# Tail of the Vector engine program: finishing the last output row tiles after the slot loop

A Trainium2 kernel in raw Bass, reviewed for correctness before it was run.

## The reference

~~~python
import math
import jax, jax.numpy as jnp
from jax import lax
import numpy as np
D_MODEL = 1024
BATCH = 1
SEQ = 512
DEPTH = 1
DIFF_HEADS = 4
DIFF_QK_DIM = 64
DIFF_V_DIM = 2 * DIFF_QK_DIM
DIFF_WIDTH = DIFF_HEADS * DIFF_V_DIM
MOBA_HEADS = 8
MOBA_HEAD_DIM = 64
MOBA_WIDTH = MOBA_HEADS * MOBA_HEAD_DIM
MOBA_BLOCK = 256
MOBA_TOPK = 3
MOBA_Q_CHUNK = 16
MIX_WIDTH = DIFF_WIDTH + MOBA_WIDTH
IN_WIDTH = 4 * DIFF_WIDTH + 4 * MOBA_WIDTH
N_BUCKETS = 32
MAX_DISTANCE = 128
N_BIAS_HEADS = DIFF_HEADS + MOBA_HEADS
Q_BLOCK = 128
NORM_EPS = 1e-6
SUBLN_EPS = 1e-5
NEG = -1e30
kernel_name = "hymba_diff_moba_hybrid"
def rmsnorm(x, g, eps=NORM_EPS):
    xf = x.astype(jnp.float32)
    ms = jnp.mean(xf * xf, axis=-1, keepdims=True)
    return (xf * lax.rsqrt(ms + eps) * g.astype(jnp.float32)).astype(x.dtype)
def rel_bucket(dist):
    n = jnp.maximum(dist, 0)
    max_exact = N_BUCKETS // 2
    nf = jnp.maximum(n, 1).astype(jnp.float32)
    large = max_exact + (jnp.log(nf / max_exact) / math.log(MAX_DISTANCE / max_exact)
                         * (N_BUCKETS - max_exact)).astype(jnp.int32)
    large = jnp.minimum(large, N_BUCKETS - 1)
    return jnp.where(n < max_exact, n, large)
def diff_attention(q, k, v, lam, lambda_init, subln_g, bias_tab):
    B, H, S = q.shape[0], q.shape[1], q.shape[2]
    scale = DIFF_QK_DIM ** -0.5
    nqb = S // Q_BLOCK
    q_blocks = jnp.moveaxis(q.reshape(B, H, nqb, Q_BLOCK, 2, DIFF_QK_DIM), 2, 0)
    k_pos = jnp.arange(S)
    def one_block(args):
        qb, blk = args
        q_pos = blk * Q_BLOCK + jnp.arange(Q_BLOCK)
        dist = q_pos[:, None] - k_pos[None, :]
        bias = jnp.moveaxis(bias_tab[rel_bucket(dist)], -1, 0)
        logits = jnp.einsum('bhqcd,bhkcd->bhcqk', qb, k).astype(jnp.float32) * scale
        logits = logits + bias[None, :, None].astype(jnp.float32)
        logits = jnp.where(dist >= 0, logits, -jnp.inf)
        p = jax.nn.softmax(logits, axis=-1)
        w = p[:, :, 0] - lam * p[:, :, 1]
        return jnp.einsum('bhqk,bhkd->bhqd', w.astype(v.dtype), v)
    out = lax.map(one_block, (q_blocks, jnp.arange(nqb)))
    out = jnp.moveaxis(out, 0, 2).reshape(B, H, S, DIFF_V_DIM)
    return rmsnorm(out, subln_g, SUBLN_EPS) * (1.0 - lambda_init)
def moba_attention(q, k, v, bias_tab):
    B, H, S, D = q.shape
    scale = D ** -0.5
    nb = -(-S // MOBA_BLOCK)
    pad = nb * MOBA_BLOCK - S
    kp = jnp.pad(k, ((0, 0), (0, 0), (0, pad), (0, 0)))
    vp = jnp.pad(v, ((0, 0), (0, 0), (0, pad), (0, 0)))
    kb = kp.reshape(B, H, nb, MOBA_BLOCK, D)
    vb = vp.reshape(B, H, nb, MOBA_BLOCK, D)
    k_mean = jnp.mean(kb.astype(jnp.float32), axis=3)
    top = max(1, min(MOBA_TOPK, nb - 1))
    bias_flat = bias_tab.T.reshape(-1)
    head_off = (jnp.arange(H) * N_BUCKETS)[None, :, None, None, None]
    nc = S // MOBA_Q_CHUNK
    q_chunks = jnp.moveaxis(q.reshape(B, H, nc, MOBA_Q_CHUNK, D), 2, 0)
    gather_blocks = jax.vmap(jax.vmap(lambda blocks, idx: blocks[idx]))
    blk_off = jnp.arange(MOBA_BLOCK)
    def one_chunk(args):
        qb, ci = args
        t0 = ci * MOBA_Q_CHUNK
        q_pos = t0 + jnp.arange(MOBA_Q_CHUNK)
        cur = t0 // MOBA_BLOCK
        gate = jnp.einsum('bhqd,bhnd->bhqn', qb.astype(jnp.float32), k_mean)
        gate = jnp.where(jnp.arange(nb) < cur, gate, NEG)
        _, idx = lax.top_k(gate, top)
        valid = idx < cur
        k_sel = gather_blocks(kb, idx)
        v_sel = gather_blocks(vb, idx)
        k_sel_pos = idx[..., None] * MOBA_BLOCK + blk_off
        s_sel = jnp.einsum('bhqd,bhqtkd->bhqtk', qb, k_sel).astype(jnp.float32) * scale
        dist_sel = q_pos[:, None, None] - k_sel_pos
        s_sel = s_sel + bias_flat[head_off + rel_bucket(dist_sel)].astype(jnp.float32)
        s_sel = jnp.where(valid[..., None], s_sel, -jnp.inf)
        s_sel = s_sel.reshape(B, H, MOBA_Q_CHUNK, top * MOBA_BLOCK)
        k_own = lax.dynamic_slice_in_dim(kb, cur, 1, axis=2)[:, :, 0]
        v_own = lax.dynamic_slice_in_dim(vb, cur, 1, axis=2)[:, :, 0]
        dist_own = q_pos[:, None] - (cur * MOBA_BLOCK + blk_off)[None, :]
        bias_own = jnp.moveaxis(bias_tab[rel_bucket(dist_own)], -1, 0)
        s_own = jnp.einsum('bhqd,bhkd->bhqk', qb, k_own).astype(jnp.float32) * scale
        s_own = s_own + bias_own[None].astype(jnp.float32)
        s_own = jnp.where(dist_own >= 0, s_own, -jnp.inf)
        p = jax.nn.softmax(jnp.concatenate([s_sel, s_own], axis=-1), axis=-1)
        p_sel = p[..., :top * MOBA_BLOCK].reshape(B, H, MOBA_Q_CHUNK, top, MOBA_BLOCK)
        p_own = p[..., top * MOBA_BLOCK:]
        return (jnp.einsum('bhqtk,bhqtkd->bhqd', p_sel.astype(v.dtype), v_sel)
                + jnp.einsum('bhqk,bhkd->bhqd', p_own.astype(v.dtype), v_own))
    out = lax.map(one_chunk, (q_chunks, jnp.arange(nc)))
    return jnp.moveaxis(out, 0, 2).reshape(B, H, S, D)
def setup_inputs(seed: int = 0) -> dict:
    key = jax.random.key(seed)
    ks = jax.random.split(key, 8)
    x = jax.random.normal(ks[0], (BATCH, SEQ, D_MODEL), jnp.float32)
    norm_pre_g = 1.0 + 0.02 * jax.random.normal(ks[1], (DEPTH, D_MODEL), jnp.float32)
    w_in = jax.random.normal(ks[2], (DEPTH, D_MODEL, IN_WIDTH), jnp.float32) * D_MODEL ** -0.5
    diff_lambda = 0.1 * jax.random.normal(ks[3], (DEPTH, 4, DIFF_QK_DIM), jnp.float32)
    diff_subln_g = 1.0 + 0.02 * jax.random.normal(ks[4], (DEPTH, DIFF_V_DIM), jnp.float32)
    w_out = jax.random.normal(ks[5], (DEPTH, MIX_WIDTH, D_MODEL), jnp.float32) * MIX_WIDTH ** -0.5
    norm_post_g = 1.0 + 0.02 * jax.random.normal(ks[6], (DEPTH, D_MODEL), jnp.float32)
    rel_bias = 0.2 * jax.random.normal(ks[7], (N_BUCKETS, N_BIAS_HEADS), jnp.float32)
    return {"x": x, "norm_pre_g": norm_pre_g, "w_in": w_in, "diff_lambda": diff_lambda,
            "diff_subln_g": diff_subln_g, "w_out": w_out, "norm_post_g": norm_post_g,
            "rel_bias": rel_bias}
def reference(x, norm_pre_g, w_in, diff_lambda, diff_subln_g, w_out, norm_post_g, rel_bias):
    B, S, _ = x.shape
    splits = [DIFF_WIDTH, 2 * DIFF_WIDTH, 3 * DIFF_WIDTH, 4 * DIFF_WIDTH,
              4 * DIFF_WIDTH + MOBA_WIDTH, 4 * DIFF_WIDTH + 2 * MOBA_WIDTH,
              4 * DIFF_WIDTH + 3 * MOBA_WIDTH]
    bias_diff = rel_bias[:, :DIFF_HEADS]
    bias_moba = rel_bias[:, DIFF_HEADS:]
    for layer in range(DEPTH):
        h = rmsnorm(x, norm_pre_g[layer])
        u = jnp.einsum('bsd,de->bse', h, w_in[layer])
        dq, dk, dv, dg, mq, mk, mv, mg = jnp.split(u, splits, axis=-1)
        lambda_init = 0.8 - 0.6 * math.exp(-0.3 * layer)
        lp = diff_lambda[layer].astype(jnp.float32)
        lam = jnp.exp(jnp.sum(lp[0] * lp[1])) - jnp.exp(jnp.sum(lp[2] * lp[3])) + lambda_init
        to_qk = lambda t: jnp.transpose(t.reshape(B, S, DIFF_HEADS, 2, DIFF_QK_DIM), (0, 2, 1, 3, 4))
        dvh = jnp.transpose(dv.reshape(B, S, DIFF_HEADS, DIFF_V_DIM), (0, 2, 1, 3))
        a_out = diff_attention(to_qk(dq), to_qk(dk), dvh, lam, lambda_init,
                               diff_subln_g[layer], bias_diff)
        a_out = jnp.transpose(a_out, (0, 2, 1, 3)).reshape(B, S, DIFF_WIDTH) * jax.nn.silu(dg)
        to_h = lambda t: jnp.transpose(t.reshape(B, S, MOBA_HEADS, MOBA_HEAD_DIM), (0, 2, 1, 3))
        b_out = moba_attention(to_h(mq), to_h(mk), to_h(mv), bias_moba)
        b_out = jnp.transpose(b_out, (0, 2, 1, 3)).reshape(B, S, MOBA_WIDTH) * jax.nn.silu(mg)
        y = jnp.einsum('bse,ed->bsd', jnp.concatenate([a_out, b_out], axis=-1), w_out[layer])
        x = x + rmsnorm(y, norm_post_g[layer])
    return x
_drawn_inputs = setup_inputs
def setup_inputs(seed=0):
    import zlib
    import numpy as np
    out = dict(_drawn_inputs(seed))
    spreads = {}
    factors = {'diff_lambda': 8.0, 'diff_subln_g': 4.119, 'norm_post_g': 3.88}
    for name, (base, spread) in spreads.items():
        noise = np.random.default_rng([zlib.crc32(name.encode()), seed]).standard_normal(out[name].shape)
        drawn = base * np.exp(spread * noise) if base else spread * noise
        out[name] = __import__('jax').numpy.asarray(drawn.astype(out[name].dtype))
    for name, factor in factors.items():
        out[name] = (out[name] * factor).astype(out[name].dtype)
    return out
~~~

## The kernel before

This version passed the check below.

Parts that the change does not touch are left out, as marked.

~~~python
import math
from contextlib import ExitStack
import concourse.bass as bass
from concourse import mybir
def bass_hymba_diff_moba_layer(
    nc: bass.Bass,
    x: bass.AP,
    norm_pre_g: bass.AP,
    w_in: bass.AP,
    diff_lambda: bass.AP,
    diff_subln_g: bass.AP,
    w_out: bass.AP,
    norm_post_g: bass.AP,
    rel_bias: bass.AP,
    out: bass.AP,
):
    fp32 = mybir.dt.float32
    fp16 = mybir.dt.float16
    ALU = mybir.AluOpType
    ACT = mybir.ActivationFunctionType
    P = 128
    SEQ, DM = x.shape[1], x.shape[2]
    TILES = SEQ // P
    KT = DM // P
    WIDTH = SEQ
    DH = 64
    CHUNKS = WIDTH // P
    DIFF_HEADS = 4
    HEADS = rel_bias.shape[1]
    BUCKETS = rel_bias.shape[0]
    MAX_DISTANCE = 128
    NORM_EPS, SUBLN_EPS = 1e-6, 1e-5
    LAMBDA_INIT = 0.8 - 0.6 * math.exp(-0.3 * 0)
    MASKED = -3e38
    W_SCALE = 64.0
    Q_SCALE = DH ** -0.5 / W_SCALE
    U_SCALE = 1.0 / W_SCALE
    ROOT_MEAN = DM ** -0.5
    GATE_SCALE = 2.0 * W_SCALE
    D = WIDTH
    GROUPS = [("v", 0, 2 * D), ("q", 0, 0), ("k", 0, D), ("q", 1, 4 * D), ("k", 1, 5 * D), ("v", 1, 6 * D),
              ("g", 1, 7 * D), ("g", 0, 3 * D)]
    GROUP = {(kind, region): g for g, (kind, region, _) in enumerate(GROUPS)}
    IN_UNITS = len(GROUPS) * TILES
    Y_UNITS = 2 * TILES
    UNITS = IN_UNITS + Y_UNITS
    QUARTERS = 4 * (len(GROUPS) + 2)
    FIRST = [("v", 0, t) for t in range(TILES)] + [("q", 0, 0), ("q", 0, 1), ("k", 0, 0)]
    ORDER = FIRST + [("k", 0, 1), ("q", 0, 2), ("q", 0, 3), ("k", 0, 2), ("k", 0, 3)]
# ... lines 50 to 52 left out
    UNIT = {name: u for u, name in enumerate(ORDER)}
    FIRST_UNITS = len(FIRST)
# ... lines 55 to 57 left out
    LAST_OF_GROUP = [max(u for u in range(UNITS) if unit_of(u)[3] == g) for g in range(len(GROUPS) + 2)]
    STEPS = [(0, t, c) for c in range(CHUNKS) for t in (3, 0, 2, 1)]
    STEPS += [(1, t, c) for t in range(TILES) for c in range(CHUNKS)]
    NSTEP = len(STEPS)
    SLOTS = NSTEP + 2
    HALF = NSTEP // 2
    MORE = [j for j in range(HALF) if j % 2 == 0] + [20, 22] + list(range(24, 32))
    shares = [(2, 2) if j in MORE else (2, 1) for j in range(SLOTS)]
    quarters = iter((u, q) for u in range(FIRST_UNITS, UNITS) for q in range(4))
    FILL = [tuple([next(quarters) for _ in range(n)] for n in share) for share in shares]
    FILL_END = [[u for part in FILL[j] for u, q in part if q == 3] for j in range(SLOTS)]
    WARM_UP = (8, 2, 8)
    XRES_SLOT = {29 + t: t for t in range(TILES)}
    STORE_SLOT = {32: 0, 33: 1}
    LAST_UNIT = UNITS - 1
    FILL_LAST = [uq for uq in quarters if uq[0] < LAST_UNIT]
    FILL_LAST.sort(key=lambda uq: (uq[0] == LAST_UNIT - 1) * (1 + uq[1] // 2))
    HALF_COLS = [slice(0, WIDTH // 2), slice(WIDTH // 2, WIDTH)]
    LAST_UNITS = [u for u, q in FILL_LAST if q == 3]
    SPLIT_AT_UNIT = [[4], [5, 6], [7, 8], [9, 10], [11], [12], [13]]
    SPLIT_SLOTS = [0, 1] + list(range(4, 12)) + list(range(13, 29))
    SPLIT_IN_SLOT = [[14 + n for n, slot in enumerate(SPLIT_SLOTS) if slot == j] for j in range(SLOTS)]
    TURN_ORDER = [(t, half) for t in range(TILES) for half in range(2)]
    TURN_SLOT = {26: [(0, 0), (0, 1)], 27: [(1, 0), (1, 1)], 31: [(2, 0), (2, 1)], 33: [(3, 0)]}
    POST_SLOT = {(r, n): r * HALF + 4 * n + 5 for r in range(2) for n in range(4)}
    X_PARTS = [2] + [1] * (TILES - 1)
# ... lines 84 to 95 left out
    ROW = SEQ + P
    bias_rows = nc.dram_tensor("bias_rows", (HEADS, ROW), fp32, kind="Internal")
# ... lines 98 to 107 left out
    with ctx:
        def sb(name, shape, dt=fp32):
            return ctx.enter_context(nc.sbuf_tensor(name, shape, dt))
        def sem(name):
            return ctx.enter_context(nc.semaphore(name))
# ... lines 113 to 165 left out
        unit_ps = ctx.enter_context(nc.psum_tensor("unit_ps", [P, 2, 512], fp32))
        score_ps = ctx.enter_context(nc.psum_tensor("score_ps", [P, 4, 512], fp32))
        o_ps = ctx.enter_context(nc.psum_tensor("o_ps", [P, 2, 512], fp32))
# ... lines 169 to 643 left out
        def _(dve):
            def split(n):
                g, k = n // 4, 2 * (n % 4)
                dve.wait_ge(split_hi, n + 1)
                src = stage[:, n % 4, :].rearrange("p (k n) -> p k n", k=2)
                if g < len(GROUPS):
                    nc.vector.scalar_tensor_tensor(w_lo[:, g % 3, k, :], src[:, 0, :], g_cols[:, k:k + 1],
                                                   w_hi[:, g % 3, k, :], ALU.mult, ALU.subtract)
                    nc.vector.scalar_tensor_tensor(w_lo[:, g % 3, k + 1, :], src[:, 1, :],
                                                   g_cols[:, k + 1:k + 2], w_hi[:, g % 3, k + 1, :], ALU.mult,
                                                   ALU.subtract).then_inc(split_lo, 1)
                else:
                    nc.vector.scalar_tensor_tensor(w_lo[:, g % 3, k:k + 2, :], src, W_SCALE,
                                                   w_hi[:, g % 3, k:k + 2, :], ALU.mult,
                                                   ALU.subtract).then_inc(split_lo, 1)
            def unit(u):
                kind, r, i, g = unit_of(u)
                src = unit_ps[:, u % 2, :]
                if kind == "y":
                    dve.wait_ge(y_squared, u - IN_UNITS + 1)
                    if u == IN_UNITS:
                        dve.wait_ge(gpost_loaded, 16)
                    if i >= 2:
                        dve.wait_ge(stored[i % 2], 16)
                    cols = slice(r * WIDTH, (r + 1) * WIDTH)
                    nc.vector.tensor_tensor(y_sb[:, i % 2, cols], src, g_row[:, cols], ALU.mult)\
                        .then_inc(y_weighted, 1)
                    return
                dve.wait_ge(unit_read, u + 1)
                if kind == "g" and r == 0:
                    nc.vector.scalar_tensor_tensor(tanh_sb[:, u % 2, :], tanh_sb[:, u % 2, :], 1.0, src,
                                                   ALU.add, ALU.mult).then_inc(unit_freed, 1)
                    dve.wait_ge(unit_freed, u + 1)
                    dve.wait_ge(diff_normed, DIFF_HEADS)
                    nc.vector.tensor_tensor(gates[:, 0, i, :], gates[:, 0, i, :], tanh_sb[:, u % 2, :],
                                            ALU.mult).then_inc(diff_gated, 1)
                    return
                if kind == "g":
                    ins = nc.vector.scalar_tensor_tensor(gates[:, r, i, :], tanh_sb[:, u % 2, :], 1.0, src,
                                                         ALU.add, ALU.mult)
                else:
                    if kind == "v":
                        hi, lo = (a[:, i, r * WIDTH:(r + 1) * WIDTH] for a in (v_hi, v_lo))
                    elif kind == "q":
                        hi, lo = (a[:, r * CHUNKS + i, :] for a in (q_hi, q_lo))
                    else:
                        hi, lo = (a[:, r * CHUNKS + i, :] for a in (k_hi, k_lo))
                    ins = nc.vector.scalar_tensor_tensor(lo, src, Q_SCALE if kind == "q" else U_SCALE, hi,
                                                         ALU.mult, ALU.subtract)
                ins.then_inc(unit_freed, 1)
            def x_norm(t, part=0):
                dve.wait_ge(x_rstd_ready, t + 1)
                n = DM // X_PARTS[t]
                cols = slice(part * n, (part + 1) * n)
                nc.vector.tensor_scalar(x_sb[:, t, cols], x_sb[:, t, cols], x_rstd[:, t:t + 1], 1.0,
                                        ALU.mult, ALU.mult).then_inc(xs_ready, 1)
            def x_lo(t, part=0):
                dve.wait_ge(ht_hi_ready, x_count(t, part))
                dst, src = x_part(t, part)
                nc.vector.tensor_tensor(dst[:, 1], src, dst[:, 0], ALU.subtract).then_inc(ht_ready, 1)
            def logits(i):
                r, t, c = STEPS[i]
                n = (t + 1) * P
                if i >= 2:
                    dve.wait_ge(p_hi_ready, i - 1)
                    dve.wait_ge(p_split, i - 1)
                dve.wait_ge(score_ready, i + 1)
                if i == HALF:
                    dve.wait_ge(strips_loaded[1], 16)
                for m in range(2):
                    h = c if r == 0 else DIFF_HEADS + 2 * c + m
                    nc.vector.tensor_tensor_reduce(out=probs[:, i % 2, m, 0:n], in0=score_ps[:, 2 * (i % 2) + m, 0:n],
                                                   in1=strips[:, h, 0:n][:, ::-1], scale=-1.0, scalar=-MASKED,
                                                   op0=ALU.add, op1=ALU.min,
                                                   accum_out=negmax[:, i, m:m + 1]).then_inc(logits_ready, 1)
            def normalizers(i):
                r, t, c = STEPS[i]
                n = (t + 1) * P
                dve.wait_ge(exp_done, 2 * (i + 1))
                nc.vector.reciprocal(rsums[:, place(i), :], sums[:, place(i), :]).then_inc(rsum_ready, 1)
                if r == 0:
                    dve.wait_ge(rsum_ready, i + 1)
                    if i == 0:
                        dve.wait_ge(lam_ready, 1)
                    nc.vector.scalar_tensor_tensor(ratio[:, i:i + 1], rsums[:, place(i), 1:2], neglam[:, :],
                                                   sums[:, place(i), 0:1], ALU.mult, ALU.mult)\
                        .then_inc(ratio_ready, 1)
                    dve.wait_ge(ratio_ready, i + 1)
                    p0, p1 = probs[:, i % 2, 0, 0:n], probs[:, i % 2, 1, 0:n]
                    nc.vector.scalar_tensor_tensor(p0, p1, ratio[:, i:i + 1], p0, ALU.mult,
                                                   ALU.add).then_inc(combined, 1)
            def p_lo(i):
                r, t, c = STEPS[i]
                n = (t + 1) * P
                dve.wait_ge(p_hi_ready, i + 1)
                hi, lo = (p_halves[:, i % 2, h * p_blocks(i) * P:(h + 1) * p_blocks(i) * P]
                          .rearrange("p (m n) -> p m n", m=1 + r) for h in range(2))
                nc.vector.tensor_tensor(lo, probs[:, i % 2, 0:1 + r, 0:n], hi, ALU.subtract)\
                    .then_inc(p_split, 1)
            def a_lo(t, half):
                dve.wait_ge(a_hi_ready, TURN_ORDER.index((t, half)) + 1)
                dve.wait_ge(gated if half else diff_gated, t + 1)
                nc.vector.scalar_tensor_tensor(a_halves[half][:, WIDTH:2 * WIDTH], gates[:, half, t, :],
                                               1.0 / GATE_SCALE, a_halves[half][:, 0:WIDTH], ALU.mult,
                                               ALU.subtract).then_inc(a_split, 1)
            def head_rows(r, n, dst):
                i0 = r * HALF + 4 * n
                o = i0 // 4
                dve.wait_ge(values_done, i0 + 4)
                dve.wait_ge(rsum_ready, i0 + 4)
                heads = 4 * (1 + r)
                f = rsums[:, i0:i0 + 4, 0] if r == 0 else rsums[:, i0:i0 + 4, :].rearrange("p i m -> p (i m)")
                nc.vector.tensor_tensor(dst, o_ps[:, o % 2, :].rearrange("p (h d) -> p h d", h=heads),
                                        f.unsqueeze(2).to_broadcast([P, heads, WIDTH // heads]),
                                        ALU.mult).then_inc(o_freed, 1)
            def gate_moba(t):
                if t:
                    dve.wait_ge(gated, t)
                head_rows(1, t, heads_out[:, :].rearrange("p (h d) -> p h d", h=2 * CHUNKS))
                dve.wait_ge(o_freed, TILES + t + 1)
                nc.vector.tensor_tensor(gates[:, 1, t, :], heads_out[:, :], gates[:, 1, t, :],
                                        ALU.mult).then_inc(gated, 1)
            def weigh_half(half, src):
                cols = slice(WIDTH + HALF_COLS[half].start, WIDTH + HALF_COLS[half].stop)
                nc.vector.tensor_tensor(y_sb[:, (TILES - 1) % 2, cols], src, g_row[:, cols], ALU.mult)\
                    .then_inc(y_weighted, 1)
            def finish_rows(t):
                i = t
                parts = 1 if t < TILES - 1 else 2
                dve.wait_ge(y_weighted, 2 * (i + 1) + (t == TILES - 1))
                dve.wait_ge(y_rstd_ready, i + 1)
                dve.wait_ge(xres_loaded[t], 16)
                for part in range(parts):
                    cols = slice(part * DM // parts, (part + 1) * DM // parts)
                    nc.vector.scalar_tensor_tensor(y_sb[:, t % 2, cols], y_sb[:, t % 2, cols],
                                                   y_rstd[:, t:t + 1], stage[:, t, cols], ALU.mult,
                                                   ALU.add).then_inc(y_ready, 1)
            dve.wait_ge(x_loaded[0], 16)
            nc.vector.tensor_tensor_reduce(out=heads_out[:, :], in0=x_sb[:, 0, DM // 2:], in1=x_sb[:, 0, DM // 2:],
                                           scale=1.0 / DM, scalar=NORM_EPS, op0=ALU.mult, op1=ALU.add,
                                           accum_out=x_half_sq[:, :]).then_inc(x_half_squared, 1)
            dve.wait_ge(g_turned, 1)
            nc.vector.tensor_scalar(g_cols[:, :], unit_ps[:, 0, 0:KT], W_SCALE, 1.0, ALU.mult,
                                    ALU.mult).then_inc(g_scaled, 1)
            dve.wait_ge(g_scaled, 1)
            x_norm(0, 0)
            x_norm(0, 1)
            split(0)
            x_lo(0, 0)
            x_lo(0, 1)
            split(1)
            x_norm(1)
            split(2)
            split(3)
            x_norm(2)
            x_lo(1)
            x_norm(3)
            dve.wait_ge(small_loaded, 32)
            dve.wait_ge(x_half_squared, 1)
            for i in range(2):
                nc.vector.tensor_tensor_reduce(out=heads_out[:, i * DH:(i + 1) * DH], in0=lam_in[:, 2 * i, :],
                                               in1=lam_in[:, 2 * i + 1, :], scale=1.0, scalar=0.0,
                                               op0=ALU.mult, op1=ALU.add,
                                               accum_out=lam_dot[:, i:i + 1]).then_inc(lam_dots, 1)
            for u in range(FIRST_UNITS):
                if u + 2 < TILES:
                    x_lo(u + 2)
                for n in SPLIT_AT_UNIT[u]:
                    split(n)
                unit(u)
                if u == 2:
                    dve.wait_ge(lam_exps, 1)
                    nc.vector.scalar_tensor_tensor(neglam[:, :], lam_exp[:, 1:2], -LAMBDA_INIT,
                                                   lam_exp[:, 0:1], ALU.add, ALU.subtract)\
                        .then_inc(lam_ready, 1)
            dve.wait_ge(strips_loaded[0], 16)
            for j in range(SLOTS):
                if j < NSTEP:
                    logits(j)
                if j >= 1 and j <= NSTEP:
                    p_lo(j - 1)
                for t, half in TURN_SLOT.get(j, []):
                    a_lo(t, half)
                if j < NSTEP:
                    normalizers(j)
                for (r, n), s in POST_SLOT.items():
                    if s == j and r == 1:
                        gate_moba(n)
                for (r, n), s in POST_SLOT.items():
                    if s == j - 1 and r == 0:
                        head_rows(0, n, gates[:, 0, :, n * P:(n + 1) * P])
                for t in range(TILES - 1):
                    if UNIT["y", 1, t] in (FILL_END[j - 1] if j else []):
                        finish_rows(t)
                for n in SPLIT_IN_SLOT[j]:
                    split(n)
                for u in FILL_END[j]:
                    unit(u)
            a_lo(TILES - 1, 1)
            for u in LAST_UNITS:
                unit(u)
            finish_rows(TILES - 2)
            dve.wait_ge(y_squared, Y_UNITS)
            weigh_half(0, unit_ps[:, LAST_UNIT % 2, 0:WIDTH // 2])
            dve.wait_ge(y_squared, Y_UNITS + 1)
            weigh_half(1, score_ps[:, 0, 0:WIDTH // 2])
            finish_rows(TILES - 1)
_INS = ["x", "norm_pre_g", "w_in", "diff_lambda", "diff_subln_g", "w_out", "norm_post_g", "rel_bias"]
def kernel(**inputs):
    import numpy as _np
    import concourse.bacc as _bacc
    from concourse import mybir as _mybir
    from concourse.bass_utils import run_bass_kernel_spmd as _run
    nc = _bacc.Bacc("TRN2", target_bir_lowering=False, num_devices=1)
    arrays, args = {}, []
    for name in _INS:
        a = _np.ascontiguousarray(inputs[name])
        arrays[f"in_{name}_dram"] = a
        args.append(nc.dram_tensor(f"in_{name}_dram", a.shape, _mybir.dt.from_np(a.dtype),
                                   kind="ExternalInput").ap())
    shape = arrays["in_x_dram"].shape
    args.append(nc.dram_tensor("out_dram", shape, _mybir.dt.float32, kind="ExternalOutput").ap())
    bass_hymba_diff_moba_layer(nc, *args)
    r = _run(nc, [arrays], core_ids=[0])
    return r.results[0]["out_dram"]
~~~

## The change

The change shortens the Vector engine's tail after the slot loop. Row tiles are finished (output weight times reciprocal RMS, plus the residual) by `finish_rows` from inside the loop, one slot after each tile's second output unit. The tail then runs the leftover units, weighs the two halves of the last unit and finishes the last tile in two parts. With one step fewer between the leftover units and `weigh_half(0, ...)`, the critical end of the kernel should start sooner.

~~~diff
--- before.py
+++ after.py
@@ -841,9 +841,8 @@
                     unit(u)
             a_lo(TILES - 1, 1)
             for u in LAST_UNITS:
                 unit(u)
-            finish_rows(TILES - 2)
             dve.wait_ge(y_squared, Y_UNITS)
             weigh_half(0, unit_ps[:, LAST_UNIT % 2, 0:WIDTH // 2])
             dve.wait_ge(y_squared, Y_UNITS + 1)
             weigh_half(1, score_ps[:, 0, 0:WIDTH // 2])
~~~

## The check

The check is the build for the chip, then a run in the instruction-level simulator with its race detector on. The run must end, and the outputs must be finite and agree with the reference within bounds. The ways it can end:

A. it passes
B. a data race: two accesses to the same memory (SBUF, PSUM or DRAM) that nothing orders, a PSUM bank conflict among them
C. a semaphore race: a wait that different increments can meet, or an increment or clear that is not ordered with a wait and can change what the wait sees
D. deadlock or hang: instructions wait on each other for ever, whether the build finds the cycle, the simulator stops, or the run times out
E. NaN or inf turns up in an output or on the way
F. wrong values: finite, but they differ from the reference by more than the check allows
G. a read of memory that was never written or still holds another tile's data, or an access out of bounds
H. the build refuses the kernel: no space, an operand or instruction that the hardware rules do not allow, or a check of the builder such as low-precision accumulation
I. the chip stops the program with an error

## The review, before the run

The question is whether the slot loop already finishes tile 2, so that the removed call was redundant.

**Where tile 2 is finished.** The loop calls `finish_rows(t)` only under `if UNIT["y", 1, t] in (FILL_END[j - 1] if j else [])`, so only units that end in slots 0 to 32 count.
- `GROUPS` has 8 entries and `TILES` is 4, so `IN_UNITS` is 32, `Y_UNITS` 8 and `UNITS` 40. `FIRST_UNITS` is 7.
- `NSTEP` is 32 and `SLOTS` 34. `MORE` has 8 + 2 + 8 = 18 slots of four quarters. The other 16 slots have three, giving 72 + 48 = 120 quarters.
- Those 120 quarters are 30 units, 7 to 36. Units 37, 38 and 39 remain, `FILL_LAST` takes those below 39, and `LAST_UNITS` is [37, 38].

The definition of `ORDER` for y units is partly left out. However, `finish_rows` waits `y_weighted >= 2 * (i + 1)`, and unit 39 is the second half of tile 3. Both fit the order (0,0), (1,0), (0,1), (1,1), (0,2), (1,2), (0,3), (1,3).

- Tile 0's second half is unit 33. It needs quarter 108, which falls in slot 30, so the tile is finished in slot 31.
- Tile 1's second half is unit 35. It needs quarter 116, which falls in slot 32, so the tile is finished in slot 33. Both match `STORE_SLOT = {32: 0, 33: 1}`.
- Tile 2's second half is unit 37, which is in `LAST_UNITS` and in no `FILL_END`. The loop never finishes tile 2.

A second argument agrees. If the loop had finished tile 2, the old version would have scaled it twice and raised `y_ready` once too often, yet that version passed. The removed line was the only call for tile 2.

**`y_ready` counts.** Before: 1 (tile 0) + 1 (tile 1) + 1 (tile 2) + 2 (tile 3, `parts` = 2) = 5. After: 4. The store code is not shown. To be ordered in the passing version, the store of tile 3's second part must have waited for the fifth increment, because `.then_inc(y_ready, 1)` is the only signal that follows that write. That wait now stops at 4 for ever. This place deserves the least trust.

**What happens on the way.** The store of tile 2 presumably waits for 3. The first part of `finish_rows(3)` now meets that, so the store sends unfinished rows from `y_sb[:, 0, :]`. The first part of tile 3 waits for 4, which is met by the second part. The wait for 5 is stuck. The wrong rows would fail the comparison too, but the run does not end.

**Race before the hang?**
- Tile 2's bytes in `y_sb[:, 0]` are last written by units 36 and 37. `finish_rows(3)` waits `y_weighted >= 9`, which covers both before it raises `y_ready`, so the early store reads ordered data.
- Nothing writes `y_sb[:, 0]` after unit 37.
- Tile 3 lives in `y_sb[:, 1]`. Unit 38 waits `stored[1]` for tile 1's store before overwriting it, and this is unchanged.

**Other semaphores.**
- `y_weighted` reaches 7 from units 32 to 38 plus 2 from `weigh_half`, which is 9. The wait `2 * (i + 1) + (t == TILES - 1)` for tile 3 is 9, so it is met.
- `y_squared` waits, `Y_UNITS` and `Y_UNITS + 1`, are unchanged, and so are `unit_ps` and `score_ps` use.
- `y_rstd_ready >= 4` covers the dropped wait for 3.
- `xres_loaded[2]` loses its shown wait. The residual in `stage[:, 2]` is then unused by the Vector engine.

**Shapes, numerics, build.** No operand or allocation changes. Only one instruction and its waits disappear, so nothing new can be refused and no new uninitialised read appears.

Chances: A 1%, B 2%, C 1%, D 92%, E 0.5%, F 3%, G 0.3%, H 0.1%, I 0.1%.

Forecast: D

## The result

The version deadlocked.

~~~text
DeadlockException: Deadlock detected!
simulate(): machine quiescent with 5 timeline(s) still parked — deadlock:
  core 0 I-274: parked on SemWait { wait: SyncWait { sync_type: semaphore, id: 175, ant_name: Some("y_ready"), wait_mode: sem_ge_imm, wait_value: Some(5), wait_reg: None }, receive_overhead_ns: 0 }
  core 0 I-3639: parked on SemWait { wait: SyncWait { sync_type: semaphore, id: 97, ant_name: Some("barrier_Pool_Activation_PE_DVE_SP_release"), wait_mode: sem_ge_imm, wait_value: Some(1), wait_reg: None }, receive_overhead_ns: 4 }
  core 0 I-3641: parked on SemWait { wait: SyncWait { sync_type: semaphore, id: 97, ant_name: Some("barrier_Pool_Activation_PE_DVE_SP_release"), wait_mode: sem_ge_imm, wait_value: Some(1), wait_reg: None }, receive_overhead_ns: 12 }
  core 0 I-3643: parked on SemWait { wait: SyncWait { sync_type: semaphore, id: 97, ant_name: Some("barrier_Pool_Activation_PE_DVE_SP_release"), wait_mode: sem_ge_imm, wait_value: Some(1), wait_reg: None }, receive_overhead_ns: 11 }
  core 0 I-3647: parked on SemWait { wait: SyncWait { sync_type: semaphore, id: 96, ant_name: Some("barrier_Pool_Activation_PE_DVE_SP_gather"), wait_mode: sem_ge_imm, wait_value: Some(4), wait_reg: None }, receive_overhead_ns: 8 }
  Core 0: SP is stuck at I-274 (DMACopy, kernel.py:316): y_ready (Sem175) is 4 and must be >= 5. Everything found on this core that adds to it has run; DVE I-3632 (TensorScalarPtr, kernel.py:778) is the last in program order.
  Core 0: PE is stuck at I-3641 (EventSemaphore, just after kernel.py:510): barrier_Pool_Activation_PE_DVE_SP_release (Sem97) is 0 and must be >= 1. PL I-3648 (EventSemaphore) would add 4, but comes 1 instruction after I-3647, where PL is stuck.
  Core 0: DVE is stuck at I-3643 (EventSemaphore, just after kernel.py:778): barrier_Pool_Activation_PE_DVE_SP_release (Sem97) is 0 and must be >= 1. PL I-3648 (EventSemaphore) would add 4, but comes 1 instruction after I-3647, where PL is stuck.
  Core 0: PL is stuck at I-3647 (EventSemaphore, just after kernel.py:383): barrier_Pool_Activation_PE_DVE_SP_gather (Sem96) is 3 and must be >= 4. SP I-3644 (Drain, just after kernel.py:316) would add 1, but comes 3 instructions after I-274, where SP is stuck.
  Core 0: ACT is stuck at I-3639 (EventSemaphore, just after kernel.py:528): barrier_Pool_Activation_PE_DVE_SP_release (Sem97) is 0 and must be >= 1. PL I-3648 (EventSemaphore) would add 4, but comes 1 instruction after I-3647, where PL is stuck.
~~~

## The repair

A later version passed the same check. Against the failing version:

~~~diff
--- before.py
+++ after.py
@@ -836,18 +836,20 @@
                     if UNIT["y", 1, t] in (FILL_END[j - 1] if j else []):
                         finish_rows(t)
                 for n in SPLIT_IN_SLOT[j]:
                     split(n)
                 for u in FILL_END[j]:
                     unit(u)
             a_lo(TILES - 1, 1)
             for u in LAST_UNITS:
                 unit(u)
+                if u == UNIT["y", 1, TILES - 2]:
+                    finish_rows(TILES - 2)
             dve.wait_ge(y_squared, Y_UNITS)
             weigh_half(0, unit_ps[:, LAST_UNIT % 2, 0:WIDTH // 2])
             dve.wait_ge(y_squared, Y_UNITS + 1)
             weigh_half(1, score_ps[:, 0, 0:WIDTH // 2])
             finish_rows(TILES - 1)
 _INS = ["x", "norm_pre_g", "w_in", "diff_lambda", "diff_subln_g", "w_out", "norm_post_g", "rel_bias"]
 def kernel(**inputs):
     import numpy as _np
     import concourse.bacc as _bacc
~~~

## Why

**The fault.** The deleted line `finish_rows(TILES - 2)` was the only call for tile 2. The call in the slot loop runs only if `UNIT["y", 1, t] in (FILL_END[j - 1] if j else [])`, so it reaches only units that end in slots 0 to 32.

The shares decide which units those are.
- `MORE` holds 18 slots with four quarters, and the other 16 of the 34 slots have three: 72 + 48 = 120 quarters.
- They cover 30 units, 7 to 36.
- `FILL_LAST` takes the quarters of units below 39, so `LAST_UNITS` is [37, 38].
- Slot 33 is the last trip, so that test never looks at `FILL_END[33]` (unit 36); `unit(36)` itself still runs in slot 33.

Tile 2's second half is unit 37 if the y units run tile by tile. That order is in left-out lines. The repair supports it: its test sits inside `for u in LAST_UNITS:` and must fire for the count to be complete.

**The count.** In the code shown, `y_ready` rises only in `finish_rows`. Tiles 0 and 1 add one each from the loop. Tile 3 has `parts` = 2 and adds two. Tile 2 should add one. The passing version reaches 1 + 1 + 1 + 2 = 5, and the changed version stops at 4.

**The message.** In code order, DVE's tail runs the leftover units, both `weigh_half` calls and `finish_rows(TILES - 1)`, then goes to the closing barrier. All of it completes: DVE is parked at I-3643, just after kernel.py:778, and the last adder to `y_ready` in program order, I-3632, has run.

SP's program has the DMACopy I-274, with its Drain I-3644 three instructions later. I-274 waits for `y_ready` >= 5 and the value is 4. "Everything found on this core that adds to it has run", so no instruction holds the missing increment. It no longer exists.

The other four stops follow from this one. Pool's I-3647 needs the gather semaphore at 4 and sees 3, because SP's Drain has not run. PE, DVE and ACT wait for the release that Pool's I-3648 would give. The root is one absent increment, and no cycle is needed to explain the stop.

**The repair.** The two added lines call `finish_rows(TILES - 2)` right after the unit that completes tile 2. This restores the fifth increment and also the work: the multiplication by `y_rstd` and the addition of the residual in `stage[:, 2]`. It cures the fault rather than silencing the check.

The call can run there. It waits for `y_weighted` >= 6, and units 32 to 37 supply six. It writes `y_sb[:, 0]`, while unit 38 writes `y_sb[:, 1]`. The placement before unit 38 is not what removes the deadlock, since the version before the change had the call after both units and passed.

**What is not settled.** The store code is left out. That I-274 carries the second part of tile 3 is inferred from the count. It is also inferred, and not shown by the run, that tile 2's store waited for 3 and so left early with unfinished rows: tile 3's first part would have raised the count to 3. Lowering the last wait to 4 would then end the run with wrong rows (not run).

## On a chip

Yes, it would hang on a chip too: by the code, nothing ever raises `y_ready` to 5, so SP would wait there for ever. The Trainium skill, page "Debugging Trainium Hangs", names unsatisfiable semaphore waits as a cause of kernel hangs and says that an execute outliving its timeout returns `NRT_TIMEOUT` or, where the core's overflow bit is set, status 1204. No chip run is shown.

## The review in hindsight

The review was right in both letter and cause. The deciding step was to test whether the deleted call was redundant by counting the quarters: 120 quarters end at unit 36, so "Tile 2's second half is unit 37, which is in `LAST_UNITS` and in no `FILL_END`."

It backed this with an argument that does not need the left-out `ORDER` lines: had the loop also finished tile 2, the old version would have scaled it twice, and that version passed.

The second decisive step was the count "Before: 1 (tile 0) + 1 (tile 1) + 1 (tile 2) + 2 (tile 3, `parts` = 2) = 5. After: 4." The tool printed the same two numbers.

It inferred the unseen wait for 5 from the only increment that follows the last write, instead of treating the hidden store as unknowable. It also separated the probable early store of tile 2 from the hang and chose the one that shows first: the run stops before any comparison of values. No real flaw shows in the steps that carried the forecast.

## What to carry to other kernels

When a call is deleted from a tail because a loop seems to make it already, work out which indices the loop condition really reaches, including the last trip when it looks at `j - 1`. Then recount each semaphore that the call raised against the largest value any engine waits for. Where the waiting code is out of sight, the total in a version that passed is a good guide to that value. When most engines are parked at a closing barrier, look for an engine stopped before its drain.
